# A change to a kernel

A Trainium2 kernel in raw Bass. Each change is traced through the code before it is run; then its result is given, and at the end why.

## The inputs

From the reference program:

~~~python
D_MODEL = 1024
BATCH = 1
SEQ = 512
DEPTH = 1
NSA_HEADS = 16
NSA_KV_GROUPS = 2
NSA_HEADS_PER_GROUP = NSA_HEADS // NSA_KV_GROUPS
NSA_HEAD_DIM = 64
CMP_BLOCK = 32
CMP_STRIDE = 16
CMP_HIDDEN = 256
SLC_BLOCK = 64
SLC_TOPN = 16
WINDOW = 512
Q_BLOCK = 128
ROPE_THETA = 500000.0
ROPE_DIM = NSA_HEAD_DIM // 4
FORCED_SCORE = 1.0e4
RET_HEADS = 8
RET_KEY_DIM = 64
RET_VAL_DIM = 128
RET_CHUNK = 128
RET_ROPE_THETA = 10000.0
D_FF = 2816
EPS = 1e-6
GN_EPS = 1e-5
NEG_INF = -1e30
NSA_Q_W = NSA_HEADS * NSA_HEAD_DIM
NSA_KV_W = NSA_KV_GROUPS * NSA_HEAD_DIM
NSA_GATE_W = 3 * NSA_HEADS
RET_QK_W = RET_HEADS * RET_KEY_DIM
RET_V_W = RET_HEADS * RET_VAL_DIM
IN_WIDTHS = (NSA_Q_W, NSA_KV_W, NSA_KV_W, NSA_KV_W, NSA_KV_W, NSA_KV_W, NSA_KV_W,
             NSA_GATE_W, RET_QK_W, RET_QK_W, RET_V_W, RET_V_W, 2 * D_MODEL)
D_IN = sum(IN_WIDTHS)
CHUNK = 64
D_MIX = D_MODEL
DIFF_HEADS = 4
DIFF_QK_DIM = 64
DIFF_V_DIM = 2 * DIFF_QK_DIM
DIFF_WIDTH = DIFF_HEADS * DIFF_V_DIM
def setup_inputs(seed=0):
    out = dict(first_inputs(seed))
    for name, value in second_inputs(seed + 1).items():
        if name != "x":
            out[name + "_2"] = value
    return out
def setup_inputs(seed=0):
    import zlib
    import numpy as np
    out = dict(_drawn_inputs(seed))
    spreads = {}
    factors = {'ffn1_norm': 5.458,
     'mix_norm': 4.074,
     'cmp_pos_emb': 3.727,
     'ret_gn_gain': 8.0,
     'ffn2_norm': 7.522,
     'final_norm': 2.933,
     'rel_bias_2': 3.162,
     'ada_b_2': 4.879,
     'norm_g_2': 3.673,
     'diff_q_norm_2': 8.0,
     'diff_k_norm_2': 8.0,
     'diff_lambda_2': 5.944,
     'diff_sub_norm_2': 4.576,
     'mla_q_a_norm_2': 8.0,
     'mla_kv_a_norm_2': 8.0,
     'w_uq_2': 3.551,
     'w_uk_2': 3.914,
     'mla_q_norm_2': 8.0,
     'mla_k_norm_2': 8.0}
    for name, (base, spread) in spreads.items():
        noise = np.random.default_rng([zlib.crc32(name.encode()), seed]).standard_normal(out[name].shape)
        drawn = base * np.exp(spread * noise) if base else spread * noise
        out[name] = __import__('jax').numpy.asarray(drawn.astype(out[name].dtype))
    for name, factor in factors.items():
        out[name] = (out[name] * factor).astype(out[name].dtype)
    return out
~~~

## The kernel

This version passes the check below. Parts that the changes do not touch are left out, as marked.

~~~python
from contextlib import ExitStack
import math
import numpy as np
import concourse.bass as bass
from concourse import mybir
F32 = mybir.dt.float32
F32R = mybir.dt.float32r
BF16 = mybir.dt.bfloat16
I32 = mybir.dt.int32
ALU = mybir.AluOpType
ACT = mybir.ActivationFunctionType
AX = mybir.AxisListType.X
P = 128
S = 512
D = 1024
KD = D // P
NT = S // P
FF = 2816
KF = FF // P
HALF_F = KF // 2
EPS = 1e-6
GN_EPS = 1e-5
NEG = -1e30
HEADS = 16
GROUPS = 2
DH = 64
NCMP = (S - 32) // 16 + 1
NCP = 32
NROW = 2 * NCP
RH = 8
SCALE = DH ** -0.5
MLA_SCALE = 192 ** -0.5
LAM_INIT = 0.8 - 0.6 * math.exp(-0.3 * 0)
W_Q, W_KC, W_VC, W_KS, W_VS, W_KW, W_VW, W_G = 0, 1024, 1152, 1280, 1408, 1536, 1664, 1792
W_RQ, W_RK, W_RV, W_RG, W_GM = 1840, 2352, 2864, 3888, 4912
Z_DQ, Z_DK, Z_DV, Z_CQ, Z_CKV, Z_KR, Z_G = 0, 512, 1024, 1536, 1792, 1920, 1984
STEP_BUCKET = list(range(15, -1, -1)) + list(range(17, 32))
STEP_AT = [-3.0e8, -90, -63, -45, -31, -22, -15, -11, -7, -6, -5, -4, -3, -2, -1, 0,
           1, 2, 3, 4, 5, 6, 7, 8, 12, 16, 23, 32, 46, 64, 91]
NSTEP = 32
STEPS = 12
STEP_ORDER = [0, 2, 4, 6, 1, 3, 5, 7]
C_ID, C_ONE = 0, 128
C_COSN, C_SINN, C_COSR, C_SINR = (256 + 512 * i for i in range(4))
C_SWAP, C_CAUS, C_CM01, C_CADD = (2304 + 128 * i for i in range(4))
C_PERM = C_CADD + 128
C_MISC = C_PERM + 128
C_HALF = C_MISC + 8
C_Z1, C_Z2, C_ZK = C_HALF, C_HALF + 64, C_HALF + 128
C_END = C_HALF + 256
(G_F1, G_MIX, G_F2, G_FIN, G_N2, G_GN) = (8 * i for i in range(6))
G_DQ, G_DK, G_SUB, G_QA, G_KVA, G_QN, G_QP, G_KN, G_KP, G_LAM = 48, 49, 50, 51, 53, 54, 55, 56, 57, 58
G_C, G_ADAB, G_MOD, G_EPS, G_GNEPS, G_MISC, G_RST = 64, 72, 96, 124, 125, 126, 132
G_END = 136
G_EPS2, G_ROOT, G_OUT = 120, 0, 8
N_VEC = 96
def constants():
    c = np.zeros((P, C_END), np.float32)
    c[:, C_ID:C_ID + P] = np.eye(P)
    c[:, C_ONE:C_ONE + P] = 1.0
    c[:, C_Z1 + 31] = 1.0
    c[:64, C_Z2 + 30] = 1.0
    c[64:, C_Z2 + 31] = 1.0
    c[:64, C_ZK:C_ZK + 2] = 1.0
    for b in (0, 64):
        for i in range(8):
            c[b + i + 8, C_SWAP + b + i] = 1.0
            c[b + i, C_SWAP + b + i + 8] = 1.0
    t = np.arange(S, dtype=np.float32)
    for half, rot, theta, cc, cs in ((8, 16, 500000.0, C_COSN, C_SINN), (32, 64, 10000.0, C_COSR, C_SINR)):
        f = (np.float32(theta) ** (-(np.arange(half, dtype=np.float32) * np.float32(2.0) / np.float32(rot)))).astype(np.float32)
        ang = (t[None, :] * f[:, None]).astype(np.float32).astype(np.float64)
        c[:, cc:cc + S] = 1.0
        for b in (0, 64):
            for o in (0, half):
                c[b + o:b + o + half, cc:cc + S] = np.cos(ang)
                c[b + o:b + o + half, cs:cs + S] = np.sin(ang) if o else -np.sin(ang)
    k = np.arange(P)
    c[:, C_CAUS:C_CAUS + P] = np.where(k[None, :] <= k[:, None], 0.0, NEG)
    for j in range(NT):
        q = j * P + np.arange(P)
        seen = np.zeros((P, NCP), np.float32)
        seen[:, :NCMP] = (16 * np.arange(NCMP)[None, :] + 31) <= q[:, None]
        c[:, C_CM01 + j * NCP:C_CM01 + (j + 1) * NCP] = seen
        c[:, C_CADD + j * NCP:C_CADD + (j + 1) * NCP] = np.where(seen > 0, 0.0, NEG)
    for rep in range(4):
        for i, b in enumerate(STEP_BUCKET):
            c[b, C_PERM + rep * NSTEP + i] += 1.0
            if i:
                c[STEP_BUCKET[i - 1], C_PERM + rep * NSTEP + i] -= 1.0
            c[rep * NSTEP + i, C_MISC] = STEP_AT[i]
    c[:, C_MISC + 1] = (10000.0 ** (-((np.arange(P) % 32).astype(np.float32) / np.float32(32)).astype(np.float64))).astype(np.float32)
    c[k % 64 < 32, C_MISC + 1] *= -1.0
    lg = np.log(1.0 - 2.0 ** (-5.0 - np.arange(RH)))
    d = np.arange(S)[None, :] - np.arange(P)[:, None]
    decay = np.where(d[None] >= 0, np.exp(np.maximum(d, 0)[None] * lg[:, None, None]), 0.0) * SCALE
    return c, decay.astype(np.float32)
def build(nc, A, out):
    ctx = ExitStack()
    with ctx:
        ctx.enter_context(nc.allow_non_contiguous_dma(reason="short vectors of one number a feature"))
        names = {}
        def sem(name):
# ... lines 104 to 110 stand in the diff
                offset = base[0]
                base[0] += (size + 31) // 32 * 32
            assert offset + size <= 229344, (name, offset + size)
            return nc.alloc_sbuf_tensor_at(name, shape, dt, offset=offset)
        cst = at("cst", [P, C_END], F32)
        col = at("col", [P, G_END], F32)
        mstat = at("mstat", [P, 2, 16], F32)
        x = at("x", [P, KD, S], F32)
        h_hi = at("h_hi", [P, KD, S], F32R)
        h_lo = at("h_lo", [P, KD, S], F32R)
        xg = at("xg", [P, KD, S], F32, base[0] - KD * S * 4)
        w_raw = [at(f"w_raw{i}", [P, 2048], F32) for i in range(2)]
        w_hi = [at(f"w_hi{i}", [P, 2048], F32R) for i in range(2)]
        w_lo = [at(f"w_lo{i}", [P, 2048], F32R) for i in range(2)]
        ARENA = base[0]
        KB = 1024
        u_hi = at("u_hi", [P, HALF_F, S], F32R, ARENA)
        u_lo = at("u_lo", [P, HALF_F, S], F32R, ARENA + 22 * KB)
        silu = [at(f"silu{i}", [P, S], F32, ARENA + (44 + 2 * i) * KB) for i in range(2)]
        act_f = at("act_f", [P, S], F32, ARENA + 48 * KB)
        ada_sum = at("ada_sum", [P, 3 * D], F32, ARENA + 50 * KB)
        ada_w = [at(f"ada_w{i}", [P, 3 * D // 2], F32, ARENA + 62 * KB + i * 6 * KB) for i in range(3)]
        sq = [at(f"sq{i}", [P, S], F32, ARENA + (84 + 2 * i) * KB) for i in range(2)]
        std = at("std", [P, S], F32, ARENA + 88 * KB)
        sq_w = [at(f"sq_w{i}", [P, S], F32, ARENA + (50 + 2 * i) * KB) for i in range(2)]
        sqsum_w = at("sqsum_w", [P, S], F32, ARENA + 54 * KB)
        std_w = at("std_w", [P, S], F32, ARENA + 56 * KB)
        rsx = at("rsx", [P, S], F32, ARENA + 96 * KB)
        rs = std
        tmp = at("tmp", [P, S], F32, ARENA + 92 * KB)
        tmp2 = at("tmp2", [P, S], F32, ARENA + 94 * KB)
        sqsum = at("sqsum", [P, S], F32, ARENA + 80 * KB)
        swapped = [at(f"swapped{i}", [P, S], F32, ARENA + kb * KB) for i, kb in enumerate((94, 27, 90, 32))]
        sqg = [at(f"sqg{i}", [P, S], F32, ARENA + (60 + 2 * i) * KB) for i in range(2)]
        sqgsum = at("sqgsum", [P, S], F32, ARENA + 64 * KB)
        rsf = at("rsf", [P, S], F32, ARENA + 78 * KB)
        xin = at("xin", [P, NT, D], F32, ARENA)
        xsq = at("xsq", [P, D], F32, ARENA + 84 * KB)
        xstat = at("xstat", [P, 3, NT], F32, ARENA + 98 * KB + 32)
        vrow = at("vrow", [N_VEC, P], F32, ARENA + 16 * KB)
        a_hi = at("a_hi", [P, KD, S], F32R, ARENA)
        a_lo = at("a_lo", [P, KD, S], F32R, ARENA + 16 * KB)
        N0 = ARENA + 32 * KB
        qT = at("qT", [P, KD, S], F32, N0)
        kv_c = at("kv_c", [P, 2, S], F32, N0 + 16 * KB)
        kv_s = at("kv_s", [P, 2, S], F32, N0 + 20 * KB)
        kz = at("kz", [P, 2, GROUPS, S], F32, N0 + 24 * KB)
        mask = at("mask", [P, S], F32, N0 + 32 * KB)
        vtok = at("vtok", [P, NT, 256], F32, N0 + 40 * KB)
        gates = at("gates", [P, NT, 48], F32, N0 + 44 * KB)
        T3 = at("T3", [P, 2, 16, NROW], F32, ARENA)
        w1 = at("w1", [P, 16, 256], F32, ARENA + 8 * KB + 256)
        w1v = [at(f"w1v{i}", [P, n, 256], F32, o) for i, (n, o) in enumerate(((8, ARENA + 84 * KB), (4, ARENA + 80 * KB), (4, N0 + 34 * KB)))]
        hid = at("hid", [P, 256], F32, ARENA + 25 * KB)
        posT = at("posT", [P, 2, 16], F32, ARENA + 25 * KB)
        pos_tok = at("pos_tok", [16, P], F32, ARENA + 26 * KB + 64)
        gl = [at(f"gl{i}", [P, 256], F32, ARENA + (27 + i) * KB) for i in range(2)]
        hidT = at("hidT", [P, 2, 2, GROUPS, NCP], F32, ARENA + 29 * KB)
        w2 = at("w2", [P, 2, 2, 128], F32, ARENA + 30 * KB)
        hrep = at("hrep", [P, 2, GROUPS, 4, NCP], F32, N0 + 20 * KB)
        kcz = at("kcz", [P, 2, GROUPS, NCP], F32, N0 + 45 * KB)
        kcr = at("kcr", [P, GROUPS, NCP], F32, N0 + 45 * KB + 512)
        vcz = at("vcz", [P, 4, GROUPS, DH], F32, ARENA + 78 * KB)
        pTc = at("pTc", [P, NT, 4, P], F32, N0 + 16 * KB)
        sc = [at(f"sc{i}", [P, HEADS, NCP], F32, N0 + (34 + 2 * i) * KB) for i in range(2)]
        sstat = at("sstat", [P, 3, HEADS], F32, N0 + 38 * KB)
        kct = [at(f"kct{i}", [P, GROUPS, NCP], F32, N0 + 38 * KB + 512 + 256 * i) for i in range(2)]
        Pm = [at(f"Pm{i}", [P, 2, S], F32, ARENA + (80 + 4 * i) * KB) for i in range(2)]
        PTm = [at(f"PTm{i}", [P, 2, S], F32, ARENA + (88 + 4 * i) * KB) for i in range(2)]
        rq = at("rq", [P, 4, S], F32, N0)
        rk = at("rk", [P, 4, S], F32, N0 + 8 * KB)
        rv = at("rv", [P, NT, 1024], F32, N0 + 16 * KB)
        dec = [at(f"dec{i}", [P, S], F32, N0 + (40 + 2 * i) * KB)[:, :] for i in range(2)] + [cst[:, C_COSN:C_COSN + S], cst[:, C_SINN:C_SINN + S]]
        rS = [at(f"rS{i}", [P, S], F32, N0 + (44, 46, 36, 38)[i] * KB) for i in range(4)]
        rsum = at("rsum", [P, NT, 4], F32, ARENA + 98 * KB)
        rstd = at("rstd", [P, S], F32, N0 + 38 * KB)
        rinv = at("rinv", [P, S], F32, N0 + 44 * KB)
        ro = at("ro", [P, RH, S], F32, ARENA + 80 * KB)
        r_hi = at("r_hi", [P, KD, S], F32R, N0)
        r_lo = at("r_lo", [P, KD, S], F32R, N0 + 16 * KB)
        rout = at("rout", [P, S], F32, N0 + 36 * KB)
        rsil = [at(f"rsil{i}", [P, S], F32, N0 + (32, 34, 40, 42)[i] * KB) for i in range(4)]
        m_hi = at("m_hi", [P, KD, S], F32R, ARENA + 64 * KB)
        m_lo = at("m_lo", [P, KD, S], F32R, ARENA + 80 * KB)
        sg = [cst[:, C_COSN:C_COSN + S], cst[:, C_SINN:C_SINN + S]]
        mixed, mt = cst[:, C_COSR:C_COSR + S], cst[:, C_SINR:C_SINR + S]
        ang = [at(f"ang{i}", [P, S], F32, ARENA + (50 + 2 * i) * KB) for i in range(4)]
        posi = at("posi", [P, S], I32, ARENA + 58 * KB)
        poci = at("poci", [P, NT], I32, ARENA + 76 * KB)
        rbt = at("rbt", [32, 4], F32, ARENA + 76 * KB + 64)
        sc_f = at("sc_f", [P, KD], F32, ARENA + 82 * KB)
        lamt = at("lamt", [P, 8], F32, ARENA + 76 * KB + 192)
        step = [at(f"step{i}", [P, S], BF16, ARENA + (16 + i) * KB) for i in range(STEPS)]
        bout = [at(f"bout{i}", [P, S], F32, ARENA + (28 + 2 * i) * KB) for i in range(2)]
        EARLY = 16
        first_step = [at(f"first_step{i}", [P, S], BF16, ARENA + (66 + i if i < 6 else 42 + i) * KB) for i in range(EARLY)]
        step_of = lambda i: first_step[i] if i < EARLY else step[(i - EARLY) % STEPS]
        hn = [tmp, tmp2, sqg[0], sqg[1]]
        thr = at("thr", [P, P], F32, ARENA + 72 * KB)
        dcol = at("dcol", [P, 4], F32, ARENA + 72 * KB + 512)
        dsig = at("dsig", [P, 4], F32, ARENA + 72 * KB + 544)
        wf = at("wf", [P, 48], F32, ARENA + 73 * KB)
        wsig = at("wsig", [P, 48], F32, ARENA + 73 * KB + 512)
        step_w = [at(f"step_w{i}", [P, 48], BF16, ARENA + 74 * KB + 512 + 192 * i) for i in range(6)]
        step_r = at("step_r", [P, 48], F32, ARENA + 74 * KB + 512 + 192 * 6)
        tsig = at("tsig", [P, P], F32, ARENA + 74 * KB)
        nsq = [at(f"nsq{i}", [P, S], F32, ARENA + (80 + 2 * i) * KB) for i in range(4)]
        rs_rows = [at("rs_rows0", [P, S], F32R, 16512 + 4 * C_SWAP), at("rs_rows1", [P, S], F32R, ARENA + 90 * KB)]
        pick = at("pick", [P, 64], F32R, 16512 + 4 * C_PERM)
        pick_wide = at("pick_wide", [P, 2, 4, 64], F32R, ARENA + 68 * KB)
        cosM, sinM = cst[:, C_COSN:C_COSN + S], cst[:, C_SINN:C_SINN + S]
        posb, pen = cst[:, C_COSR:C_COSR + S], cst[:, C_SINR:C_SINR + S]
        lim = col[:, G_MISC:G_MISC + NT]
        neglam = col[:, G_LAM:G_LAM + 1]
        dq = at("dq", [P, 4, S], F32, ARENA)
        dk = at("dk", [P, 4, S], F32, ARENA + 8 * KB)
        dv = at("dv", [P, NT, 512], F32, ARENA + 32 * KB)
        cqt = at("cqt", [P, 2, S], F32, ARENA + 40 * KB)
        ckr = at("ckr", [P, 2, S], F32, ARENA + 44 * KB)
        c_hi = at("c_hi", [P, 3, S], F32R, ARENA + 48 * KB)
        c_lo = at("c_lo", [P, 3, S], F32R, ARENA + 54 * KB)
        qm = at("qm", [P, 6, S], F32, ARENA + 60 * KB)
        kn = at("kn", [P, 4, S], F32, ARENA + 72 * KB)
        vm = at("vm", [P, NT, 512], F32, ARENA + 16 * KB)
        hidden = [pen] + [at(f"hidden{i}", [P, S], F32, ARENA + (52 + 2 * i) * KB)[:, :] for i in range(2)] + [posb]
        bias = at("bias", [P, NT, S], F32, ARENA + 40 * KB)
        latent2 = at("latent2", [P, 2, S], F32, ARENA + 56 * KB)
        latent_out = [cosM, sinM, latent2[:, 0, :], latent2[:, 1, :]]
        diff = at("diff", [P, 4, S], F32, ARENA + 72 * KB)
        diff_out = [diff[:, i, :] for i in range(4)]
        gate_out = [at(f"gate_out{i}", [P, S], F32, ARENA + (60 + 2 * i) * KB) for i in range(2)]
        z_hi = at("z_hi", [P, KD, S], F32R, ARENA + 16 * KB)
        z_lo = at("z_lo", [P, KD, S], F32R, ARENA + 32 * KB)
        osb = at("osb", [P, NT, D], F32, ARENA)
        gate_row = at("gate_row", [P, D], F32, ARENA + 48 * KB)
        mod_rows = [at(f"mod_rows{i}", [P, S], F32, ARENA + (62 + 2 * i) * KB) for i in range(2)]
        gate_b = at("gate_b", [P, S], F32, ARENA + 66 * KB)
        mod_turn = at("mod_turn", [16, P], F32, ARENA + 78 * KB)
        mod_dram = nc.dram_tensor("mod_scratch", [3 * D], F32, kind="Internal").ap()
        bias_dram = nc.dram_tensor("bias_scratch", [4, S, S], F32, kind="Internal").ap()
        bank = [ctx.enter_context(nc.psum_tensor(f"bank{i}", [P, S], F32)) for i in range(4)]
        turned = ctx.enter_context(nc.psum_tensor("turned", [P, 2, S], F32))
        bank += [turned[:, i, :] for i in range(2)]
        bank += [ctx.enter_context(nc.psum_tensor(f"bank{i}", [P, S], F32)) for i in (6, 7)]
        ident = cst[:, C_ID:C_ID + P]
        ones = cst[:, C_ONE:C_ONE + P]
        slabs = []
        first_slab, first_acc = {}, {}
        n_acc = [0]
        def rows(w):
            return w.rearrange("(k p) n -> p k n", p=P)
        def stage(name, items, accs):
            first_slab[name] = len(slabs)
            first_acc[name] = n_acc[0]
            slabs.extend(items)
            n_acc[0] += accs
        def cols_slab(w, *spans, kt=KD):
            parts, c = [], 0
            for c0, c1 in spans:
                parts.append((0, kt, c, c + c1 - c0, w[:, :, c0:c1]))
                c += c1 - c0
            return (parts, kt, c)
        order = []
        def ffn_slabs(f):
            wg, wu = rows(A[f + "_w_gate"][0]), rows(A[f + "_w_up"][0])
            wd = rows(A[f + "_w_down"][0])
            for half in range(2):
                items = []
                for m in range(half * HALF_F, (half + 1) * HALF_F):
                    items.append(([(0, 8, 0, P, wg[:, :, m * P:(m + 1) * P]),
                                   (8, 16, 0, P, wu[:, :, m * P:(m + 1) * P])], 16, P))
                stage(f"{f}_up{half}", items, 2 * HALF_F)
                items = [([(0, HALF_F, 0, P, wd[:, half * HALF_F:(half + 1) * HALF_F, m * P:(m + 1) * P])], HALF_F, P)
                         for m in range(KD)]
                stage(f"{f}_down{half}", items, KD)
        stage("xT", [], 4)
        ffn_slabs("ffn1")
        wi = rows(A["w_in"][0])
        stage("qk", [cols_slab(wi, (c, c + 256)) for c in range(0, W_KS, 256)]
              + [cols_slab(wi, (W_KS, W_VS), (W_KW, W_VW))], 12)
        stage("vg", [cols_slab(wi[:, 4 * i:4 * i + 4, :], (W_VS, W_KW), (W_VW, W_RQ), kt=4) for i in range(2)], 4)
        stage("rqk", [cols_slab(wi, (c, c + 256)) for c in range(W_RQ, W_RV, 256)], 8)
        stage("rv", [cols_slab(wi[:, k:k + 4, :], (c, c + 512), kt=4) for c in (W_RV, W_RV + 512) for k in (0, 4)], 8)
        stage("rg", [cols_slab(wi, (c, c + 256)) for c in range(W_RG, W_GM, 256)], 8)
        wna, wnr = rows(A["w_branch_nsa"][0]), rows(A["w_branch_ret"][0])
        items = []
        for m in range(KD):
            items.append(([(0, 8, 0, P, wi[:, :, W_GM + m * P:W_GM + (m + 1) * P]),
                           (8, 16, 0, P, wna[:, :, m * P:(m + 1) * P])], 16, P))
            items.append(([(0, 8, 0, P, wi[:, :, W_GM + D + m * P:W_GM + D + (m + 1) * P]),
                           (8, 16, 0, P, wnr[:, :, m * P:(m + 1) * P])], 16, P))
        stage("merge", items, 32)
# ... lines 303 to 658 left out
                act.activation(step_of(i)[:, :], posb, ACT.Sign, bias=tsig[:, b:b + 1]).then_inc(sem("sign_ready"), 1)
# ... lines 660 to 827 left out
                act.wait_ge(sem("wide_used"), max(done_wide, 6 if h == 0 else 11 if h == 2 else 0))
# ... lines 829 to 889 left out
        def _(pe):
# ... lines 891 to 957 left out
            def widen(batch, quarter, row, n=1):
# ... lines 959 to 961 left out
                    pe.wait_ge(sem("wide_used"), j)
                elif j >= 3:
                    pe.wait_ge(sem("wide_used"), 3 if j < 5 else 21 if 21 <= j < 23 else j - 1)
                r = slice(32 * quarter, 32 * quarter + 32)
                if n == 1:
                    c = 32 * (quarter % 2) + row
                    tick(pe.matmul(wide_bank(j)[:, :], pick[:, c:c + 1].to_broadcast([P, P]), rs_rows[quarter // 2][:, :], start=True, stop=True), "wide_full")
# ... lines 969 to 1012 left out
            def ffn(f, n):
                for half in range(2):
                    for m in range(HALF_F):
# ... lines 1016 to 1019 left out
                        if f == "ffn2" and half == 0 and m == 3:
# ... lines 1021 to 1024 left out
                            pe.matmul(bank[4][:, 0:4], cst[0:32, C_PERM:C_PERM + P], rbt[:, :], start=True, stop=True)
# ... lines 1026 to 1174 left out
            for u in range(U0):
# ... lines 1176 to 1189 left out
                if u == 7:
                    pe.wait_ge(sem("kcr_ready"), 1)
                    pe.matmul(bank[7][:, 0:64], cst[:, C_SWAP:C_SWAP + P], kcr[:, :, :], start=True, stop=True).then_inc(sem("cmp_swap"), 1)
# ... lines 1193 to 1291 left out
                    pe.wait_ge(sem("sign_ready" if i % 2 else "step_ready"), i // 2 + 1)
# ... lines 1293 to 1332 left out
                    pe.wait_ge(sem("wide_used"), 3)
# ... lines 1334 to 1347 left out
            def widen_diff(j):
# ... lines 1349 to 1351 left out
                pe.wait_ge(sem("wide_used"), n)
                both = pick_wide[:, quarter % 2, 2 * (j % 2):2 * (j % 2) + 2, :].rearrange("p r n -> p (r n)")
                tick(pe.matmul(wide_bank(n)[:, :], both, rs_rows[quarter // 2][:, :], start=True, stop=True), "wide_full")
# ... lines 1355 to 1396 left out
                    pe.wait_ge(sem("wide_used"), 15 + 2 * h)
# ... lines 1398 to 1480 left out
        def _(dve):
# ... lines 1482 to 1521 left out
                dve.wait_ge(sem("dve_seq"), count.get("dve_seq", 0))
# ... lines 1523 to 1544 left out
            def final_norm():
# ... lines 1546 to 1558 left out
                for h in (slice(0, 64), slice(64, P)):
                    done(dve.tensor_copy(pick[h, :], ident[h, h]))
# ... lines 1561 to 1572 left out
            def inverse(batch, parts=slice(0, P)):
# ... lines 1574 to 1578 left out
                done(dve.tensor_copy(rs_rows[0][a, :], rs[a, :]))
                if batch == 2:
                    done(dve.tensor_sub(rs_rows[0][b, :], rs[a, :], rs_rows[0][a, :]), "srs")
                    return
                done(dve.tensor_sub(rs_rows[0][b, :], rs[a, :], rs_rows[0][a, :]))
                done(dve.tensor_copy(rs_rows[1][b, :], rs[b, :]))
                done(dve.tensor_sub(rs_rows[1][a, :], rs[b, :], rs_rows[1][b, :]), "srs")
            def scaled(dst, src, g, name="dve_seq"):
                j = count.get("wide_used", 0)
                dve.wait_ge(sem("wide_full"), j + 1)
                done(dve.scalar_tensor_tensor(dst, src, col[:, g:g + 1], wide_bank(j)[:, :], ALU.mult, ALU.mult), "wide_used")
# ... lines 1590 to 1803 left out
                    done(dve.tensor_scalar(hidT[:, :, i, :, 0:NCMP], turned, 0.5, None, ALU.mult), "dve_seq" if i else "hidT_ready")
# ... lines 1805 to 2025 left out
                    dve.wait_ge(sem("wide_full"), j + 1)
# ... lines 2027 to 2079 left out
                    dve.wait_ge(sem("sign_ready"), 64)
# ... lines 2081 to 2143 left out
            for v in range(len(UNITS2)):
# ... lines 2145 to 2154 left out
                if v == 7:
                    for i in range(2):
                        done(dve.tensor_copy(pick_wide[:, i, :, :], pick[:, 32 * i:32 * i + 4].unsqueeze(2).to_broadcast([P, 4, 64])), "pick_spread")
# ... lines 2158 to 2206 left out
~~~

## The check

Each version is built for the chip and then run in the instruction-level simulator with its race detector on. The run must end, and the outputs must be finite and agree with the reference within bounds. A version can fail by a data race, a semaphore race, a deadlock, NaN or inf, wrong values, a read of memory that it has not written, or a refusal by the build. The simulator fills memory that was never written with NaN and refuses most reads of bytes that still belong to an earlier tile.

## Change 1, to the kernel above

~~~diff
--- before.py
+++ after.py
@@ -104,7 +104,7 @@
             if name not in names:
                 names[name] = ctx.enter_context(nc.semaphore(name))
             return names[name]
-        base = [16512]
+        base = [16512 + 192]
         def at(name, shape, dt, offset=None):
             size = int(np.prod(shape[1:])) * 4
             if offset is None:
~~~

### Trace

1. The diff has one hunk. `base = [16512]` becomes `base = [16512 + 192]`, so the running allocator starts 192 bytes later. Every buffer placed without an offset moves (`cst`, `col`, `mstat`, `x`, `h_hi`, `h_lo`, the six weight slabs), and so does everything measured from `ARENA`, `N0` or `base[0]`. No semaphore, bank, shape or loop changes.

2. Does the space still suffice? The sum matters because the margin is below 5 KiB. `cst` takes 3208*4 = 12832 bytes, `col` 544, `mstat` 128, `x`, `h_hi` and `h_lo` 16384 each, and the six slabs 8192 each. That is 12832 + 544 + 128 + 49152 + 49152 = 111808, so `ARENA` moves from 128320 to 128512. The furthest printed tile is `xstat` at `ARENA + 98 * KB + 32`, 48 bytes long, ending at 128512 + 100432 = 228944. The assert compares with 229344, so 400 bytes remain. All printed sizes are multiples of 32, and 192 keeps that alignment.

3. Does `xg` follow? Its offset is `base[0] - KD * S * 4`, taken after `h_lo` was placed, so it still covers `h_lo` exactly.

4. Which offsets do not follow? Two lines carry the literal base: `at("rs_rows0", [P, S], F32R, 16512 + 4 * C_SWAP)` and `at("pick", [P, 64], F32R, 16512 + 4 * C_PERM)`. `cst` now begins at 16704, so both views sit 48 float columns lower inside `cst`.

5. Columns: `C_SINR` is 1792 to 2304, `C_SWAP` 2304, `C_CAUS` 2432, `C_CM01` 2560, `C_CADD` 2688, `C_PERM` 2816. Before, `rs_rows0` covered 2304 to 2816, the four spent tables. Now it covers 2256 to 2768. `pick` covered 2816 to 2880 and now covers 2768 to 2832. The two views still do not overlap each other.

6. Does the moved `pick` hurt? It covers the last 48 columns of `C_CADD`, previously under `rs_rows0`, and the first 16 of `C_PERM`, a subset of what it covered before. The `C_PERM` reader is the matmul at `f == "ffn2"` with `rbt`; fewer of its columns are touched than before. The `C_CADD` readers are left out, but that table belongs to the first block's compressed attention. Nothing printed points to a failure here.

7. Does the moved `rs_rows0` hurt? Its first 48 columns are now columns 464 to 511 of the `C_SINR` region. That region carries a second-block name: `posb, pen = cst[:, C_COSR:C_COSR + S], cst[:, C_SINR:C_SINR + S]`, and `hidden = [pen] + ...` makes it the first of four mask-sized tiles, one for each token tile.

8. Are the lives disjoint? `inverse` writes `rs_rows[0][a, :]` and `[b, :]` over all 512 columns, for several batches including `batch == 2`. PE reads them in `widen` and `widen_diff`, the latter gated by `pe.wait_ge(sem("wide_used"), n)`, with another wait on `15 + 2 * h` that advances by head. The normalisation rows are thus refilled well into the second block. The `hidden` tiles at `ARENA` + 52 KB and 54 KB overlay `c_hi` and `c_lo`, and `hidden[3]` is `posb`, read by ACT up to the Sign steps.

9. What follows from a meeting? If `inverse` writes after `hidden[0]` is filled, columns 464 to 511 of that tile become reciprocal roots. If the tile is filled between `inverse` and a widen, tokens 0 to 47 of the rows become mask numbers. Both are finite and wrong.

10. Would the race detector stop it sooner? DVE writes `rs_rows0`, and DVE waits `sign_ready` 64, consistent with DVE filling `hidden`. PE reads are tied back by `wide_full`: `scaled` waits for `j + 1`. With one writer engine and `dve_seq` waits, most clashes appear ordered. The lines that fill and read `pen` are left out, so an unordered PE read against a DVE fill remains possible.

11. Weighing: the space check closes and `pick` raises nothing printed. The certain fact is a 48-column overlap between `rs_rows0` and `pen`, two second-block buffers whose uses appear interleaved. The forecast is finite corrupted values, with a data race as the nearest alternative.

Verdict before the run: it gives wrong values (chance of passing: 8 in 100).

### Result

The version failed with a data race.

~~~text
RaceCondition: Single-core race (core 0)
WRITE(cst_49) without proper synchronization with prior op READ(rs_rows0_207) which is PE instruction #6982, but this WRITE is only synchronized with PE instructions through #6909.
Prior Instruction I-10963 :  PE Matmult wait:S[wide_used]>=3 out=[dt.float32@bank6_set:[[512, 128], [1, 512]]] in=[dt.float32r@rs_rows0_207_set:[[512, 128], [1, 512]], dt.float32r@pick_209_set+4:[[64, 128], [0, 128]]] start_tensor_calc=True stop_tensor_calc=True tile_size=(128, 128) tile_position=(0, 0)  update:S[wide_full]++1
Current Instruction I-14865 : DVE TensorScalarPtr wait:S[sign_ready]>=64 out=[dt.float32@cst_49_set+1792:[[3208, 128], [1, 512]]] in=[dt.float32@cst_49_set+1280:[[3208, 128], [1, 512]], dt.float32@col_50_set+126:[[136, 128], [1, 1]], -1000000000000000000000000000000] op0=AluOpType.is_ge reverse0=False op1=AluOpType.mult reverse1=False apply_transpose=False is_tensor_scalar_addr=False is_scalar_tensor_tensor=False is_tensor_tensor_scan=False negate_second_output=False  update:S[dve_seq]++1
~~~

## Trying a fix

Steps 4, 7 and 10 found it: the DVE write `cst_49_set+1792` is the fill of `pen`, and PE #6982 reads `rs_rows0`, whose literal 16512 now starts it at column 2256, inside `pen`. Both literals, the one of `pick` included, must follow `cst` to 16704.

~~~diff
--- before.py
+++ after.py
@@ -216,6 +216,6 @@
         tsig = at("tsig", [P, P], F32, ARENA + 74 * KB)
         nsq = [at(f"nsq{i}", [P, S], F32, ARENA + (80 + 2 * i) * KB) for i in range(4)]
-        rs_rows = [at("rs_rows0", [P, S], F32R, 16512 + 4 * C_SWAP), at("rs_rows1", [P, S], F32R, ARENA + 90 * KB)]
-        pick = at("pick", [P, 64], F32R, 16512 + 4 * C_PERM)
+        rs_rows = [at("rs_rows0", [P, S], F32R, 16512 + 192 + 4 * C_SWAP), at("rs_rows1", [P, S], F32R, ARENA + 90 * KB)]
+        pick = at("pick", [P, 64], F32R, 16512 + 192 + 4 * C_PERM)
         pick_wide = at("pick_wide", [P, 2, 4, 64], F32R, ARENA + 68 * KB)
         cosM, sinM = cst[:, C_COSN:C_COSN + S], cst[:, C_SINN:C_SINN + S]
~~~

`rs_rows0` returns to columns 2304 to 2816 of `cst` and `pick` to 2816 to 2880, so neither meets `pen`. Every printed overlay then keeps its earlier relative position, shifted by 192 bytes. The space total is unchanged: the furthest printed tile ends at 228944, below 229344. The remaining risk is a literal address or a tighter tile in a left-out line, which seems unlikely. Chance of passing: 96 in 100.

The patched version passed the check.

The run confirms that moving both views with `cst` clears the race and leaves no other fault that the check finds; it does not show that either changed line suffices alone, and the patched version was not run on a chip. The patch cures the fault by removing the overlap, adds no wait and keeps the whole change. It still repeats the base as a literal in two lines; deriving both offsets from `base[0]` as it stood before `cst` was placed would mend that too.

## Why change 1 failed

Two views of the same bytes from two engines need an order between a read and a later write; that rule comes from the message. Before the change these lines needed none, because the literal equalled the allocator's base and `rs_rows0` began exactly where `pen` ended.

The Trainium skill's architecture page says engines run in parallel and synchronize only through semaphores, with unsynced access a real hazard. A chip could so feed mask values into the matmul; whether the timing would lose was not run.

The trace in hindsight. Step 10 went wrong: "With one writer engine and `dve_seq` waits, most clashes appear ordered." One writer engine with `dve_seq` waits orders DVE only against DVE; the other party here is a PE read. The step cited `scaled` waiting `wide_full` at `j + 1`, but that wait sits before the consumer of a widened bank, and was not shown to precede the write of `pen`. The printed `dve.wait_ge(sem("sign_ready"), 64)`, on a semaphore that ACT raises at the Sign activation, does not show that PE #6982 has ended: by the message the write is only synchronized with PE instructions through #6909. The step named the race only as possible.

Step 11 then ranked finite corruption first, although a detector that stops the run comes before any comparison of outputs. The sums of steps 2, 4, 5 and 7 recount correctly. Step 2's "All printed sizes are multiples of 32" is false as written, since `xstat` takes 48 bytes; it holds for the tiles placed without an offset, which are the ones that set `ARENA`.

To carry over. When an allocator's base moves, look for literals that repeat the old base, compute the new overlap in bytes, and for each overlapped pair on two engines ask which semaphore orders the later access before expecting wrong values. Where the accesses are ordered, or both are on one engine, ask as well whether one buffer is written while the other's values are still needed.
